# A change to a kernel

A Trainium2 kernel in raw Bass. Each change is traced through the code before it is run; then its result is given, and at the end why.

## The inputs

From the reference program:

~~~python
D_MODEL = 1024
BATCH = 1
SEQ = 512
DEPTH = 2
CHUNK = 64
Q_BLOCK = 128
EPS = 1e-6
GDN_WIDTH = D_MODEL // 2
GDN_HEAD_DIM = 128
GDN_HEADS = GDN_WIDTH // GDN_HEAD_DIM
CONV_K = 4
FOX_WIDTH = D_MODEL - GDN_WIDTH
FOX_HEAD_DIM = 64
FOX_HEADS = FOX_WIDTH // FOX_HEAD_DIM
MEM_TOKENS = 256
MEM_HEADS = 4
MEM_HEAD_DIM = D_MODEL // MEM_HEADS
PEER_HEADS = 8
PEER_KEYS = 128
PEER_EXPERTS = PEER_KEYS * PEER_KEYS
PEER_QDIM = 256
PEER_HALF = PEER_QDIM // 2
PEER_TOPK = 16
PEER_TOKEN_BLOCK = 128
IN_COLS = 3 * GDN_WIDTH + GDN_WIDTH + 2 * GDN_HEADS + 3 * FOX_WIDTH + FOX_HEADS
kernel_name = "hybrid_gdn_fox_peer_trunk"
_drawn_inputs = setup_inputs
def setup_inputs(seed: int = 0) -> dict:
    key = jax.random.key(seed)
    ks = jax.random.split(key, 26)
    nrm = jax.random.normal
    D = D_MODEL
    def gain(k, n):
        return 1.0 + 0.02 * nrm(k, (DEPTH, n), jnp.float32)
    dt = jnp.exp(jax.random.uniform(ks[5], (DEPTH, GDN_HEADS), jnp.float32,
                                    minval=np.log(1e-3), maxval=np.log(1e-1)))
    return {
        "x": nrm(ks[0], (BATCH, SEQ, D), jnp.float32),
        "mem": nrm(ks[1], (BATCH, MEM_TOKENS, D), jnp.float32),
        "mix_norm": gain(ks[2], D),
        "w_in": nrm(ks[3], (DEPTH, D, IN_COLS), jnp.float32) * D ** -0.5,
        "conv_w": nrm(ks[4], (DEPTH, CONV_K, 1, 3 * GDN_WIDTH), jnp.float32) * CONV_K ** -0.5,
        "a_log": jnp.log(jax.random.uniform(ks[6], (DEPTH, GDN_HEADS), jnp.float32, minval=1.0, maxval=16.0)),
        "dt_bias": dt + jnp.log(-jnp.expm1(-dt)),
        "gdn_out_norm": gain(ks[7], GDN_HEAD_DIM),
        "fox_q_norm": gain(ks[8], FOX_HEAD_DIM),
        "fox_k_norm": gain(ks[9], FOX_HEAD_DIM),
        "fox_f_bias": 2.0 + 0.5 * nrm(ks[10], (DEPTH, FOX_HEADS), jnp.float32),
        "w_out": nrm(ks[11], (DEPTH, D, D), jnp.float32) * D ** -0.5,
        "xattn_norm": gain(ks[12], D),
        "mem_norm": gain(ks[13], D),
        "w_mq": nrm(ks[14], (DEPTH, D, D), jnp.float32) * D ** -0.5,
        "w_mkv": nrm(ks[15], (DEPTH, D, 2 * D), jnp.float32) * D ** -0.5,
        "mq_norm": gain(ks[16], MEM_HEAD_DIM),
        "mk_norm": gain(ks[17], MEM_HEAD_DIM),
        "w_mo": nrm(ks[18], (DEPTH, D, D), jnp.float32) * D ** -0.5,
        "ffn_norm": gain(ks[19], D),
        "w_pq": nrm(ks[20], (DEPTH, D, PEER_HEADS * PEER_QDIM), jnp.float32) * D ** -0.5,
        "sub_keys": nrm(ks[21], (DEPTH, 2, PEER_HEADS, PEER_KEYS, PEER_HALF), jnp.float32) * PEER_HALF ** -0.5,
        "expert_u": nrm(ks[22], (DEPTH, PEER_EXPERTS, D), jnp.float32) * D ** -0.5,
        "expert_v": nrm(ks[23], (DEPTH, PEER_EXPERTS, D), jnp.float32) * PEER_HEADS ** -0.5,
    }
def setup_inputs(seed=0):
    import zlib
    import numpy as np
    out = dict(_drawn_inputs(seed))
    spreads = {}
    factors = {'xattn_norm': 3.627, 'mem_norm': 3.042, 'mq_norm': 3.55, 'mk_norm': 3.547}
    for name, (base, spread) in spreads.items():
        noise = np.random.default_rng([zlib.crc32(name.encode()), seed]).standard_normal(out[name].shape)
        drawn = base * np.exp(spread * noise) if base else spread * noise
        out[name] = __import__('jax').numpy.asarray(drawn.astype(out[name].dtype))
    for name, factor in factors.items():
        out[name] = (out[name] * factor).astype(out[name].dtype)
    return out
~~~

## The kernel

This version passes the check below. Parts that the changes do not touch are left out, as marked.

~~~python
import concourse.bass as bass
import numpy as np
from concourse import mybir
from contextlib import ExitStack
P = 128
D = 1024
SEQ = 512
DEPTH = 2
NT = SEQ // P
DC = D // P
CH = 64
GH = 4
FH = 8
FD = 64
MEM = 256
MT = MEM // P
MH = 4
PH = 8
TOPK = 16
CONV_K = 4
NEXP_HI = 128
EPS = 1e-6
# ... lines 23 to 30 stand in the diff
                  ("fox_q", 1), ("fox_k", 1), ("mq", 2), ("mk", 2), ("dt", GH), ("a_log", GH), ("f_bias", FH)):
    PC[_name] = _at
# ... lines 33 to 35 left out
CC = {}
# ... lines 37 to 42 left out
def constants():
# ... lines 44 to 58 left out
    put("iota", np.broadcast_to(b, (P, P)))
    put("bias", np.broadcast_to(np.array([EPS, np.log(P ** -0.5), np.log(FD ** -0.5), 0.0]), (P, 4)))
    return c
# ... lines 62 to 68 stand in the diff
            return ctx.enter_context(nc.sbuf_tensor(name, shape, dt))
# ... lines 70 to 82 stand in the diff
        blk64 = cst[:, CC["blk64"]:CC["blk64"] + P]
# ... lines 84 to 87 left out
        iota = cst[:, CC["iota"]:CC["iota"] + P]
# ... lines 89 to 92 left out
        def sel(h, rows):
# ... lines 94 to 108 stand in the diff
        def over(v, n):
            b = v.shape[1]
# ... lines 111 to 131 stand in the diff
        u_tok = conv[:, 4:8, :]
        w_T = conv[:, 8:12, :]
        o_T = kbg
# ... lines 135 to 142 stand in the diff
        la = stats[:, 96:112]
# ... lines 144 to 149 left out
        glast = sb("glast", [P, GH, SEQ // CH])
# ... lines 151 to 188 stand in the diff
        w_free = [sem("w_free0"), sem("w_free1")]
        layer_left, cleared, layer_entered = sem("layer_left"), sem("cleared"), sem("layer_entered")
        local = []
        def lsem(name):
            s = sem(name)
            local.append(s)
            return s
        stage_done = lsem("stage_done")
# ... lines 197 to 210 left out
        chunk_done, state_ready, o_stored = lsem("chunk_done"), lsem("state_ready"), lsem("o_stored")
        att_done, max_ready, exp_ready, prob_ready = lsem("att_done"), lsem("max_ready"), lsem("exp_ready"), lsem("prob_ready")
        pt_done, pt_stored, pv_done, o_ready = lsem("pt_done"), lsem("pt_stored"), lsem("pv_done"), lsem("o_ready")
        ot_done, ot_stored = lsem("ot_done"), lsem("ot_stored")
        gemm_done, added = lsem("gemm_done"), lsem("added")
        xg_done, xg_stored = lsem("xg_done"), lsem("xg_stored")
# ... lines 217 to 229 stand in the diff
        def stage_end(eng, l, k):
            eng.drain().then_inc(stage_done, 1)
            eng.wait_ge(stage_done, 4 * (k + 1))
        def layer_end(eng, l):
            eng.sem_inc(layer_left, 1)
# ... lines 235 to 238 left out
        def _(sp):
            sp.dma_start(X[:], x.rearrange("(t p) d -> p t d", p=P)).then_inc(x_loaded, 16)
            with nc.sync.Fori(0, DEPTH) as l:
                w_layer = weights[bass.ds(l, 1)].rearrange("l q s p n -> (l q) s p n")
                with nc.sync.Fori(0, N_PAIRS) as q:
                    for s in range(2):
# ... lines 245 to 270 stand in the diff
            sp.wait_ge(out_stored, 16)
        @block.tensor
        def _(pe):
            mm = nc.tensor.matmul
# ... lines 275 to 302 left out
            def sums(base, items, src_mat, n=SEQ):
                for i, mat in enumerate(items):
# ... lines 305 to 308 left out
                    mm(PS[:, k % 4, 0:n], mat, src_mat[:, k % 2, 0:n], start=True, stop=True).then_inc(ss_done, 1)
            pe.wait_ge(const_loaded, 16)
# ... lines 311 to 318 stand in the diff
                    for s in range(2):
# ... lines 320 to 357 left out
                for t in range(NT):
# ... lines 359 to 361 left out
                    ts = slice(t * P, (t + 1) * P)
                    for h in range(GH):
                        hs = slice(h * P, (h + 1) * P)
# ... lines 365 to 378 left out
                def level_product(k):
# ... lines 380 to 384 left out
                    for h in range(GH):
                        hs = slice(h * P, (h + 1) * P)
# ... lines 387 to 391 left out
                for k in range(4, 4 * LEVELS):
# ... lines 393 to 397 left out
                    for h in range(GH):
                        hs = slice(h * P, (h + 1) * P)
                        last = mm(PS[:, 2 + k % 2, hs], Dinv[:, t, hs], tmp[:, 2 + k % 2, hs], start=True, stop=True)
                    if k < 4 * (LEVELS - 1):
                        for h in range(GH):
                            hs = slice(h * P, (h + 1) * P)
# ... lines 404 to 406 left out
                for t in range(NT):
                    for h in range(GH):
                        hs = slice(h * P, (h + 1) * P)
# ... lines 410 to 413 left out
                for n in range(SEQ // CH):
# ... lines 415 to 420 left out
                    for h in range(GH):
                        hs = slice(h * P, (h + 1) * P)
# ... lines 423 to 538 left out
                for q in range(2):
                    for s in range(2):
                        weights_ready(l, PAIR_PQ + q, s)
                        for m in range(4):
                            if q:
# ... lines 544 to 590 stand in the diff
        def _(act):
# ... lines 592 to 612 left out
            with nc.scalar.Fori(0, DEPTH) as l:
                act.dma_start(par[:], params[bass.ds(l, 1)].rearrange("l p n -> (l p) n")).then_inc(par_loaded, 16)
# ... lines 615 to 620 stand in the diff
                with nc.scalar.Fori(0, 3) as q:
                    for b in range(8):
                        act.wait_ge(proj_done, q * 8 + b + 1)
                        fn(raw[:, bass.ds(q * 8 + b, 1), 3:RW].rearrange("p o n -> p (o n)"), PS[:, b, :], ACT.Copy).then_inc(raw_stored, 1)
# ... lines 625 to 725 left out
                for i in range(NT * MH):
# ... lines 727 to 735 left out
                    fn(yT[:, 2 * h:2 * h + 2, t * P:(t + 1) * P], PS[:, 4 + i % 2, 0:MEM].rearrange("p (e n) -> p e n", n=P),
                       ACT.Copy).then_inc(ot_stored, 1)
                stage_end(act, l, S_XATT)
                stage_end(act, l, S_OUT2)
                rstd(2 * NT + MT, X, NT)
                stage_end(act, l, S_NORM3)
# ... lines 742 to 770 stand in the diff
        def _(dve):
# ... lines 772 to 789 left out
            def add_residual(base):
                for s in range(2):
                    for t in range(NT):
                        dve.wait_ge(gemm_done, base + s * NT + t + 1)
                        xs = X[:, t, s * 512:(s + 1) * 512]
                        v.tensor_tensor(xs, PS[:, s * NT + t, :], xs, ALU.add)
            def norm_items(base, items, apply, buf):
# ... lines 797 to 803 left out
                for i in range(n):
                    if i + 1 < n:
                        square(i + 1)
                    dve.wait_ge(rs_ready, base + i + 1)
                    apply(i, base + i)
            dve.wait_ge(const_loaded, 16)
# ... lines 810 to 817 stand in the diff
                with v.Fori(0, 12) as m:
# ... lines 819 to 903 left out
                for n in range(SEQ // CH):
# ... lines 905 to 911 left out
                    for h in range(GH):
                        hs = slice(h * P, (h + 1) * P)
# ... lines 914 to 954 left out
                def x_square(i):
                    k = 20 + i
                    src = (qx if i < MH else kx)[:, 2 * (i % MH):2 * (i % MH) + 2, :]
# ... lines 958 to 979 left out
                for i in range(NT * MH):
# ... lines 981 to 983 left out
                    v.tensor_scalar(nmax[:, i:i + 1], nmax[:, i:i + 1], (2 * P) ** -0.5, None, ALU.mult).then_inc(max_ready, 1)
                    mem_normalise(i)
                stage_end(dve, l, S_XATT)
                add_residual(8)
# ... lines 988 to 993 stand in the diff
                    dve.drain()
                    v.match_replace(scratch, best_v[:, 0:8], values, NEG)
                    v.max_index(best_i[:, 0:8], best_v[:, 0:8], values)
                    dve.drain()
                    v.max(best_v[:, 8:16], scratch)
# ... lines 999 to 1007 stand in the diff
                        v.tensor_tensor(cand.rearrange("p (a b) -> p a b", b=TOPK), along(top[:, 2 * h, :], TOPK),
                                        over(top[:, 2 * h + 1, :], TOPK), ALU.add)
# ... lines 1010 to 1017 left out
                    v.tensor_tensor(picked[:, 2, :].rearrange("p (h k) -> p h k", k=TOPK), best[:],
                                    best[:, :, 0:1].to_broadcast([P, PH, TOPK]), ALU.subtract)
                    dve.drain().then_inc(gate_diff, 1)
# ... lines 1021 to 1027 stand in the diff
                            v.tensor_tensor(hot[:, h * TOPK:(h + 1) * TOPK, :], hot[:, h * TOPK:(h + 1) * TOPK, :],
                                            over(topf[:, 2 * h + side, :], TOPK), ALU.mult)
# ... lines 1030 to 1036 left out
                    v.reciprocal(rinv[:, 0:PH], rsum[:, 0:PH])
                    dve.drain()
# ... lines 1039 to 1068 stand in the diff
        def _(pool):
# ... lines 1070 to 1075 stand in the diff
                stage_end(pool, l, S_PREP)
                stage_end(pool, l, S_GATES)
# ... lines 1078 to 1097 left out
                for k in range(4 * LEVELS):
# ... lines 1099 to 1104 left out
                    g.tensor_tensor(tmp[:, k % 2, :].rearrange("p (h n) -> p h n", n=P),
                                    A[:, t, :].rearrange("p (h n) -> p h n", n=P), over(level(k // 4), GH), ALU.mult).then_inc(lev_ready, 1)
# ... lines 1107 to 1109 left out
                pool.dma_start(memx[:], mem.rearrange("(t p) d -> p t d", p=P)).then_inc(mem_loaded, 16)
                for k in (S_OUT1, S_NORM2, S_XPROJ, S_XNORM, S_XATT, S_OUT2, S_NORM3):
# ... lines 1112 to 1118 stand in the diff
                for s in local:
                    pool.sem_clear(s)
                pool.sem_inc(cleared, 1)
def kernel(**inputs):
# ... lines 1123 to 1131 left out
    for l in range(DEPTH):
        w = a["w_in"][l]
        small = _np.zeros((D, 512), w.dtype)
# ... lines 1135 to 1142 left out
        conv = a["conv_w"][l][:, 0, :].reshape(CONV_K, 12, P).transpose(2, 1, 0).reshape(P, 12 * CONV_K)
# ... lines 1144 to 1163 left out
~~~

## The check

Each version is built for the chip and then run in the instruction-level simulator with its race detector on. The run must end, and the outputs must be finite and agree with the reference within bounds. A version can fail by a data race, a semaphore race, a deadlock, NaN or inf, wrong values, a read of memory that it has not written, or a refusal by the build. The simulator fills memory that was never written with NaN and refuses most reads of bytes that still belong to an earlier tile.

## Change 1, to the kernel above

~~~diff
--- before.py
+++ after.py
@@ -23,8 +23,12 @@
 N_PAIRS = 11
 PAIR_VS, PAIR_OUT, PAIR_MQ, PAIR_MK, PAIR_MV, PAIR_MO, PAIR_PQ = 3, 4, 5, 6, 7, 8, 9
 NEG = -1e30
-GRP = 8
-TOK_STEP = 8
+HOT = 4
+HOTS = P // HOT
+SAVED = 64
+U_PER_T = SAVED // NT
+U_SPREAD = 4
+QUAD = 4
 PC = {}
 _at = 0
 for _name, _n in (("mix", DC), ("xattn", DC), ("mem", DC), ("ffn", DC), ("conv", 12 * CONV_K), ("gdn_out", 1),
@@ -62,7 +66,9 @@
 def trunk_kernel(nc, x, mem, weights, params, consts, keys, expert_u, expert_v, out):
     f32, u32 = mybir.dt.float32, mybir.dt.uint32
     ALU, ACT, AX = mybir.AluOpType, mybir.ActivationFunctionType, mybir.AxisListType
+    f32r = mybir.dt.float32r
     gates_dram = nc.dram_tensor("gates_dram", (NEXP_HI, P, SEQ), f32, kind="Internal").ap()
+    acts_dram = nc.dram_tensor("acts_dram", (SAVED, P, SEQ), f32, kind="Internal").ap()
     ctx = ExitStack()
     with ctx:
         def sb(name, shape, dt=f32):
@@ -70,13 +76,15 @@
         def sem(name):
             return ctx.enter_context(nc.semaphore(name))
         X = sb("X", [P, NT, D])
-        hT = sb("hT", [P, DC, SEQ])
-        wring = sb("wring", [P, 2, DC, 512])
         cst = sb("cst", [P, NCONST])
         par = sb("par", [P, NPAR])
         stats = sb("stats", [P, 256])
-        ARENA = 32700
-        arena = sb("arena", [P, ARENA])
+        ARENA = 45100
+        WRING = ARENA - 2 * DC * 512
+        HT = WRING - DC * SEQ
+        base = nc.sbuf_base
+        assert base % 32 == 0
+        sb("arena", [P, ARENA])
         PS = ctx.enter_context(nc.psum_tensor("PS", [P, 8, 512], f32))
         ident = cst[:, CC["ident"]:CC["ident"] + P]
         ones = cst[:, CC["ones"]:CC["ones"] + P]
@@ -94,15 +102,12 @@
             return ident[0:rows, h:h + 1].to_broadcast([rows, P])
         def pcol(name, i=0):
             return par[:, PC[name] + i:PC[name] + i + 1]
-        def area(offset, *dims):
+        def area(name, offset, *dims, dt=f32):
             n = int(np.prod(dims))
-            assert offset + n <= ARENA, (offset, dims)
-            v = arena[:, offset:offset + n]
-            if len(dims) == 2:
-                v = v.rearrange("p (a b) -> p a b", b=dims[1])
-            elif len(dims) == 3:
-                v = v.rearrange("p (a b c) -> p a b c", b=dims[1], c=dims[2])
-            return v
+            assert offset + n <= ARENA, (name, offset, dims)
+            return nc.alloc_sbuf_tensor_at(name, [P, *dims], dt, offset=base + 4 * offset)
+        def area_r(name, offset, *dims):
+            return area(name, offset, *dims, dt=f32r)
         def along(v, n):
             a = v.shape[1]
             return v.rearrange("p (a o) -> p a o", o=1).to_broadcast([P, a, n])
@@ -111,21 +116,23 @@
             return v.rearrange("p (o b) -> p o b", o=1).to_broadcast([P, n, b])
         def heads(bank):
             return PS[:, bank, :].rearrange("p (h n) -> p h n", n=P)
-        hn = area(ARENA - 3 * D, 2, D)
-        junk = area(ARENA - D, D)
+        hT = area("hT", HT, DC, SEQ)
+        wring = area("wring", WRING, 2, DC, 512)
+        hn = area("hn", HT - 3 * D, 2, D)
+        junk = area("junk", HT - D, D)
         RW = SEQ + CONV_K - 1
-        raw = area(0, 24, RW)
+        raw = area("raw", 0, 24, RW)
         o = 24 * RW
-        conv = area(o, 12, SEQ); o += 12 * SEQ
-        fox_v = area(o, NT, 512); o += NT * 512
-        gb = area(o, GH, SEQ); o += GH * SEQ
-        qk_t = area(o, NT, 512); o += NT * 512
-        qd = area(o, GH, SEQ); o += GH * SEQ
-        tmp = area(o, 8, 512); o += 8 * 512
-        small = area(o, NT, 16); o += NT * 16
-        kbg = area(0, NT, 512)
-        kd = area(NT * 512, NT, 512)
-        vb = area(2 * NT * 512, NT, 512)
+        conv = area("conv", o, 12, SEQ); o += 12 * SEQ
+        fox_v = area("fox_v", o, NT, 512); o += NT * 512
+        gb = area("gb", o, GH, SEQ); o += GH * SEQ
+        qk_t = area("qk_t", o, NT, 512); o += NT * 512
+        qd = area("qd", o, GH, SEQ); o += GH * SEQ
+        tmp = area("tmp", o, 8, 512); o += 8 * 512
+        small = area("small", o, NT, 16); o += NT * 16
+        kbg = area("kbg", 0, NT, 512)
+        kd = area("kd", NT * 512, NT, 512)
+        vb = area("vb", 2 * NT * 512, NT, 512)
         A = hT[:, 0:4, :]
         Dinv = hT[:, 4:8, :]
         Einv = gb
@@ -135,8 +142,8 @@
         yT = hT
         state = tmp[:, 0:2, :]
         v_new = tmp[:, 2:4, :]
-        row_T = area(o, SEQ); o += SEQ
-        crow_T = area(o, SEQ); o += SEQ
+        row_T = area("row_T", o, SEQ); o += SEQ
+        crow_T = area("crow_T", o, SEQ); o += SEQ
         ss_col = stats[:, 0:14]
         rstd_col = stats[:, 14:28]
         soft = stats[:, 32:96].rearrange("p (t n) -> p t n", n=16)
@@ -151,38 +158,41 @@
         nmax = sb("nmax", [P, 32])
         rsum = sb("rsum", [P, 32])
         rinv = sb("rinv", [P, 32])
-        memx = area(0, MT, D)
-        memT = area(2048, DC, MEM)
-        qx = area(4096, DC, SEQ)
-        kx = area(8192, DC, MEM)
-        vx = area(10240, MT, D)
-        xtmp = area(12288, 8, 512)
-        qp = area(0, 16, SEQ)
-        gstage = area(8192, NEXP_HI, P)
-        po = 8192 + NEXP_HI * P
-        keys_sb = area(po, 16, P)
-        scores = area(po + 2048, 16, P)
-        rest = area(po + 4096, 4, P)
-        cand = area(po + 4608, 2 * P)
-        cand2 = area(po + 4864, 2 * P)
-        po += 5120
+        memx = area("memx", 0, MT, D)
+        memT = area("memT", 2048, DC, MEM)
+        qx = area("qx", 4096, DC, SEQ)
+        kx = area("kx", 8192, DC, MEM)
+        vx = area("vx", 10240, MT, D)
+        xtmp = area("xtmp", 12288, 8, 512)
+        h_hi, h_lo = area_r("h_hi", 0, DC, SEQ), area_r("h_lo", 4096, DC, SEQ)
+        qp = area("qp", 8192, 16, SEQ)
+        keys_sb = area("keys_sb", 16384, 16, P)
+        scores = area("scores", 18432, NT, 16 * P)
+        hotA = area("hotA", 8192, 2, HOT * P)
+        hotB = area("hotB", 9216, 2, HOT * P)
+        u_raw = area("u_raw", 10240, 2, DC * P)
+        u_hi, u_lo = area_r("u_hi", 12288, 2, DC * P), area_r("u_lo", 14336, 2, DC * P)
+        act_ring = area("act_ring", 16384, 2, SEQ)
+        picked = area("picked", 17408, 3, P)
+        digitf = area("digitf", 17792, 2, P)
+        digits = area("digits", 18048, 2, P, dt=u32)
+        gstage = area("gstage", 26624, NEXP_HI, P)
+        rest = area("rest", 43008, 4, P)
+        cand = area("cand", 43520, 2 * P)
+        cand2 = area("cand2", 43776, 2 * P)
+        v_raw = area("v_raw", 8192, 2, D)
+        v_hi, v_lo = area_r("v_hi", 17408, 2 * QUAD, D), area_r("v_lo", 25600, 2 * QUAD, D)
+        g_hi, g_lo = area_r("g_hi", 33792, 2 * QUAD, SEQ), area_r("g_lo", 37888, 2 * QUAD, SEQ)
+        gate_ring = area("gate_ring", 41984, 2, SEQ)
+        saved_ring = area("saved_ring", 43008, 2, SEQ)
+        wt_ring = area("wt_ring", 44032, 2, SEQ)
         top = sb("top", [P, 16, TOPK])
         topi = sb("topi", [P, 16, TOPK], u32)
         topf = sb("topf", [P, 16, TOPK])
         best = sb("best", [P, PH, TOPK])
         besti = sb("besti", [P, PH, TOPK], u32)
-        onehot = scores
-        picked = area(po, 3, P)
-        digitf = area(po + 3 * P, 2, P)
-        digits = area(po + 5 * P, 2, P).bitcast(u32)
-        u_ring = area(0, 4, DC, P)
-        v_grp = area(4096, GRP, D)
-        w_grp = area(4096 + GRP * D, GRP, SEQ)
-        g_ring = area(4096 + GRP * D + GRP * SEQ, 4, SEQ)
-        act_ring = area(4096 + GRP * D + (GRP + 4) * SEQ, 2, SEQ)
         pickT = sb("pickT", [P, 3, P])
-        hotA = area(po + 7 * P, 2, 4 * P)
-        hotB = area(po + 15 * P, 2, 4 * P)
+        hot_cols = sb("hot_cols", [P, 2, HOT])
         x_loaded, const_loaded, out_stored = sem("x_loaded"), sem("const_loaded"), sem("out_stored")
         par_loaded, mem_loaded, keys_loaded = sem("par_loaded"), sem("mem_loaded"), sem("keys_loaded")
         w_loaded = [sem("w_loaded0"), sem("w_loaded1")]
@@ -217,13 +227,18 @@
         sc_done, sc_stored = lsem("sc_done"), lsem("sc_stored")
         gate_diff, gate_exp, picks_ready, pickT_done, pickT_stored = (lsem("gate_diff"), lsem("gate_exp"), lsem("picks_ready"),
                                                                       lsem("pickT_done"), lsem("pickT_stored"))
-        hot_ready, spread_done, spread_stored = lsem("hot_ready"), lsem("spread_done"), lsem("spread_stored")
+        h_parts = lsem("h_parts")
+        hotA_ready, hotB_ready, spread_done, spread_stored = lsem("hotA_ready"), lsem("hotB_ready"), lsem("spread_done"), lsem("spread_stored")
         gates_out = lsem("gates_out")
-        u_loaded = [lsem(f"u_loaded{i}") for i in range(4)]
-        g_loaded = [lsem(f"g_loaded{i}") for i in range(4)]
-        v_loaded = lsem("v_loaded")
-        u_free, g_free, v_free = lsem("u_free"), lsem("g_free"), lsem("v_free")
-        act_done, gelu_done, gated = lsem("act_done"), lsem("gelu_done"), lsem("gated")
+        act_saved = [lsem("act_saved0"), lsem("act_saved1")]
+        u_loaded = [lsem("u_loaded0"), lsem("u_loaded1")]
+        v_loaded = [lsem("v_loaded0"), lsem("v_loaded1")]
+        gate_loaded = [lsem("gate_loaded0"), lsem("gate_loaded1")]
+        saved_loaded = [lsem("saved_loaded0"), lsem("saved_loaded1")]
+        uhi_ready, ulo_ready, vhi_ready, vlo_ready = lsem("uhi_ready"), lsem("ulo_ready"), lsem("vhi_ready"), lsem("vlo_ready")
+        act_done, gelu_done, wt_ready, whi_ready, wlo_ready = (lsem("act_done"), lsem("gelu_done"), lsem("wt_ready"),
+                                                               lsem("whi_ready"), lsem("wlo_ready"))
+        half_free = [lsem("saved_half_free"), lsem("fresh_half_free")]
         y_done, y_added = lsem("y_done"), lsem("y_added")
         (S_NORM1, S_PROJ, S_PREP, S_GATES, S_KQ, S_INV, S_UW, S_SCAN, S_ONORM, S_FOX, S_OUT1, S_NORM2, S_XPROJ, S_XNORM,
          S_XATT, S_OUT2, S_NORM3, S_PQ, S_PICK, S_PEER) = range(20)
@@ -245,26 +260,30 @@
                         sp.wait_ge(w_free[s], l * N_PAIRS + q + 1)
                         sp.dma_start(wring[:, s].rearrange("p c n -> p (c n)"),
                                      w_layer[bass.ds(q, 1), s].rearrange("q p n -> (q p) n")).then_inc(w_loaded[s], 16)
-                for t in range(NT):
-                    sp.wait_ge(spread_stored, 2 + (t + 1) * (2 * P // TOK_STEP))
-                    for i in range(0, NEXP_HI, 32):
-                        sp.dma_start(gates_dram[i:i + 32, :, t * P:(t + 1) * P].rearrange("i j t -> j i t"),
-                                     gstage[:, i:i + 32, :]).then_inc(gates_out, 16)
-                sp.wait_ge(stage_done, 4 * (S_PICK + 1))
-                sp.wait_ge(gates_out, NT * 64)
                 u_layer = expert_u[bass.ds(l, 1)].rearrange("l i p n -> (l i) p n")
                 v_layer = expert_v[bass.ds(l, 1)].rearrange("l (i p) n -> p (l i) n", p=P)
-                with nc.sync.Fori(0, NEXP_HI // GRP) as g:
-                    for r in range(GRP):
-                        if r == 1:
-                            sp.wait_ge(v_free, g + 1)
-                            sp.dma_start(v_grp[:], v_layer[:, bass.ds(g * GRP, GRP), :]).then_inc(v_loaded, 16)
-                        sp.wait_ge(u_free, g * GRP + r + 1)
-                        sp.dma_start(u_ring[:, r % 4].rearrange("p c n -> p (c n)"),
-                                     u_layer[bass.ds(g * GRP + r, 1)].rearrange("i p n -> (i p) n")).then_inc(u_loaded[r % 4], 16)
-                        sp.wait_ge(g_free, g * GRP + r + 1)
-                        sp.dma_start(g_ring[:, r % 4],
-                                     gates_dram[bass.ds(g * GRP + r, 1)].rearrange("i p n -> (i p) n")).then_inc(g_loaded[r % 4], 16)
+                def load_u(n, slot):
+                    sp.wait_ge(uhi_ready, n + 1)
+                    sp.wait_ge(ulo_ready, n + 1)
+                    sp.dma_start(u_raw[:, slot], u_layer[bass.ds(n, 1)].rearrange("i p n -> (i p) n")).then_inc(u_loaded[slot], 16)
+                sp.wait_ge(stage_done, 4 * (S_PQ + 1))
+                with nc.sync.Fori(0, SAVED // 2) as j:
+                    for slot in range(2):
+                        load_u(j * 2 + slot, slot)
+                sp.wait_ge(stage_done, 4 * (S_PICK + 1))
+                with nc.sync.Fori(0, SAVED // QUAD) as g:
+                    for k in range(2 * QUAD):
+                        fresh, r, slot = k // QUAD, k % QUAD, k % 2
+                        if not fresh:
+                            load_u(g * QUAD + (SAVED + r), r % 2)
+                        tile = g * QUAD + (SAVED * fresh + r)
+                        sp.wait_ge(vhi_ready, g * (2 * QUAD) + k + 1)
+                        sp.wait_ge(vlo_ready, g * (2 * QUAD) + k + 1)
+                        sp.dma_start(v_raw[:, slot], v_layer[:, bass.ds(tile, 1), :].rearrange("p o n -> p (o n)")).then_inc(v_loaded[slot], 16)
+                        sp.wait_ge(wt_ready, g * (2 * QUAD) + k + 1)
+                        sp.dma_start(gate_ring[:, slot], gates_dram[bass.ds(tile, 1)].rearrange("i p n -> (i p) n")).then_inc(gate_loaded[slot], 16)
+                        if not fresh:
+                            sp.dma_start(saved_ring[:, slot], acts_dram[bass.ds(tile, 1)].rearrange("i p n -> (i p) n")).then_inc(saved_loaded[slot], 16)
                 sp.wait_ge(stage_done, 4 * (S_PEER + 1))
                 layer_end(sp, l)
             sp.dma_start(out.rearrange("(t p) d -> p t d", p=P), X[:]).then_inc(out_stored, 16)
@@ -311,8 +330,10 @@
             for s in range(2):
                 pe.sem_inc(w_free[s], 1)
             with nc.tensor.Fori(0, DEPTH) as l:
-                pe.sem_inc(v_free, 1)
-                pe.sem_inc(u_free, 4)
+                pe.sem_inc(act_done, 2)
+                pe.sem_inc(spread_done, 2)
+                pe.sem_inc(half_free[0], 1)
+                pe.sem_inc(half_free[1], 1)
                 norm_transposes(0, NT)
                 stage_end(pe, l, S_NORM1)
                 with nc.tensor.Fori(0, 3) as q:
@@ -544,47 +565,69 @@
                                 pe.wait_ge(xg_stored, 20 + s * 4 + m + 1)
                             channel_tile(s * 4 + m, s, m, hT, SEQ, xg_done)
                         pe.drain().then_inc(w_free[s], 1)
+                pe.wait_ge(keys_loaded, l * 16 + 16)
+                pe.wait_ge(xg_stored, 36)
+                for t in range(NT):
+                    if t >= 2:
+                        pe.wait_ge(sc_stored, t - 1)
+                    for k in range(16):
+                        last = mm(PS[:, 4 * (t % 2) + k // 4, (k % 4) * P:(k % 4 + 1) * P], qp[:, k, t * P:(t + 1) * P], keys_sb[:, k, :],
+                                  start=True, stop=True)
+                    last.then_inc(sc_done, 1)
                 stage_end(pe, l, S_PQ)
-                for t in range(NT):
-                    if t == 0:
-                        pe.wait_ge(keys_loaded, l * 16 + 16)
-                    for k in range(16):
-                        last = mm(PS[:, k // 4, (k % 4) * P:(k % 4 + 1) * P], qp[:, k, t * P:(t + 1) * P], keys_sb[:, k, :], start=True, stop=True)
-                    last.then_inc(sc_done, 1)
+                def parts_product(bank_ap, a_hi, a_lo, b_hi, b_lo, first, final):
+                    mm(bank_ap, a_hi, b_hi, start=first, stop=False)
+                    mm(bank_ap, a_hi, b_lo, start=False, stop=False)
+                    return mm(bank_ap, a_lo, b_hi, start=False, stop=final)
+                def expert_acts(n, slot):
+                    pe.wait_ge(uhi_ready, n + 3)
+                    pe.wait_ge(ulo_ready, n + 3)
+                    pe.wait_ge(gelu_done, n + 1)
+                    for c in range(DC):
+                        cs = slice(c * P, (c + 1) * P)
+                        last = parts_product(PS[:, slot, :], u_hi[:, slot, cs], u_lo[:, slot, cs], h_hi[:, c, :], h_lo[:, c, :],
+                                             c == 0, c == DC - 1)
+                    last.then_inc(act_done, 1)
+                for t in range(NT):
+                    with nc.tensor.Fori(0, (U_PER_T - U_SPREAD) // 2) as j:
+                        for slot in range(2):
+                            expert_acts(j * 2 + (t * U_PER_T + slot), slot)
                     pe.wait_ge(picks_ready, t + 1)
                     for k in range(3):
                         last = nc.tensor.transpose(PS[:, 4, k * P:(k + 1) * P], picked[:, k, :], ident)
                     last.then_inc(pickT_done, 1)
-                    with nc.tensor.Fori(0, P // TOK_STEP) as j:
-                        for half in range(2):
-                            n = t * (2 * P // TOK_STEP)
-                            pe.wait_ge(hot_ready, n + j * 2 + half + 1)
-                            pe.wait_ge(spread_stored, n + j * 2 + half + 1)
-                            for e in range(4):
-                                es = slice(e * P, (e + 1) * P)
-                                last = mm(PS[:, 5 + half, es], hotB[:, half, es], hotA[:, half, es], start=True, stop=True)
-                            last.then_inc(spread_done, 1)
-                    pe.wait_ge(sc_stored, t + 1)
+                    with nc.tensor.Fori(0, U_SPREAD // 2) as j:
+                        for slot in range(2):
+                            expert_acts(j * 2 + ((t + 1) * U_PER_T - U_SPREAD + slot), slot)
+                            for m in range(HOTS // U_SPREAD):
+                                step = j * (2 * HOTS // U_SPREAD) + (t * HOTS + slot * (HOTS // U_SPREAD) + m)
+                                pe.wait_ge(hotA_ready, step + 1)
+                                pe.wait_ge(hotB_ready, step + 1)
+                                pe.wait_ge(spread_stored, step + 1)
+                                for e in range(HOT):
+                                    es = slice(e * P, (e + 1) * P)
+                                    last = mm(PS[:, 5 + m % 2, es], hotB[:, m % 2, es], hotA[:, m % 2, es], start=True, stop=True)
+                                last.then_inc(spread_done, 1)
                 stage_end(pe, l, S_PICK)
-                with nc.tensor.Fori(0, NEXP_HI // GRP) as g:
-                    for r in range(GRP):
-                        pe.wait_ge(u_loaded[r % 4], g * 32 + 16 * (r // 4) + 16)
-                        pe.wait_ge(gelu_done, g * GRP + r + 1)
-                        for c in range(DC):
-                            last = mm(PS[:, r % 2, :], u_ring[:, r % 4, c, :], hT[:, c, :], start=c == 0, stop=c == DC - 1)
-                        last.then_inc(act_done, 1)
-                        pe.drain().then_inc(u_free, 1)
-                    pe.wait_ge(v_loaded, g * 16 + 16)
-                    for i in range(2 * NT):
-                        t, half = i // 2, i % 2
-                        pe.wait_ge(y_added, g * 8 + i + 1)
-                        for r in range(GRP):
-                            if i == 0:
-                                pe.wait_ge(gated, g * GRP + r + 1)
-                            last = mm(PS[:, 2 + i % 2, :], w_grp[:, r, t * P:(t + 1) * P], v_grp[:, r, half * 512:(half + 1) * 512],
-                                      start=r == 0, stop=r == GRP - 1)
-                        last.then_inc(y_done, 1)
-                    pe.drain().then_inc(v_free, 1)
+                with nc.tensor.Fori(0, SAVED // QUAD) as g:
+                    for r in range(QUAD):
+                        expert_acts(g * QUAD + (SAVED + r), r % 2)
+                    for fresh in range(2):
+                        for i in range(2 * NT):
+                            t, half = i // 2, i % 2
+                            pe.wait_ge(y_added, g * (4 * NT) + fresh * 2 * NT + i + 1)
+                            for r in range(QUAD):
+                                k = fresh * QUAD + r
+                                if i == 0:
+                                    pe.wait_ge(vhi_ready, g * (2 * QUAD) + k + 3)
+                                    pe.wait_ge(vlo_ready, g * (2 * QUAD) + k + 3)
+                                    pe.wait_ge(whi_ready, g * (2 * QUAD) + k + 1)
+                                    pe.wait_ge(wlo_ready, g * (2 * QUAD) + k + 1)
+                                ts, hs = slice(t * P, (t + 1) * P), slice(half * 512, (half + 1) * 512)
+                                last = parts_product(PS[:, 2 + i % 4, :], g_hi[:, k, ts], g_lo[:, k, ts], v_hi[:, k, hs], v_lo[:, k, hs],
+                                                     r == 0, r == QUAD - 1)
+                            last.then_inc(y_done, 1)
+                        pe.drain().then_inc(half_free[fresh], 1)
                 stage_end(pe, l, S_PEER)
                 layer_end(pe, l)
         @block.scalar
@@ -615,6 +658,8 @@
                 act.wait_ge(par_loaded, l * 16 + 16)
                 act.sem_inc(raw_stored, 8)
                 act.sem_inc(gelu_done, 2)
+                act.sem_inc(uhi_ready, 2)
+                act.sem_inc(vhi_ready, 2)
                 act.sem_inc(spread_stored, 2)
                 rstd(0, X, NT)
                 stage_end(act, l, S_NORM1)
@@ -742,29 +787,101 @@
                 for b in range(16):
                     act.wait_ge(xg_done, 20 + b + 1)
                     fn(qp[:, b, :], PS[:, b % 8, :], ACT.Copy).then_inc(xg_stored, 1)
+                    if b < DC:
+                        fn(h_hi[:, b, :], hT[:, b, :], ACT.Copy).then_inc(h_parts, 1)
+                for t in range(NT):
+                    act.wait_ge(sc_done, t + 1)
+                    fn(scores[:, t, :], PS[:, 4 * (t % 2):4 * (t % 2) + 4, :].rearrange("p b n -> p (b n)"), ACT.Copy).then_inc(sc_stored, 1)
                 stage_end(act, l, S_PQ)
-                for t in range(NT):
-                    act.wait_ge(sc_done, t + 1)
-                    fn(scores[:, :, :].rearrange("p k n -> p (k n)"), PS[:, 0:4, :].rearrange("p b n -> p (b n)"), ACT.Copy).then_inc(sc_stored, 1)
+                def split_u(n, half_n, slot):
+                    act.wait_ge(u_loaded[slot], half_n * 16 + 16)
+                    act.wait_ge(act_done, n + 1)
+                    fn(u_hi[:, slot, :], u_raw[:, slot, :], ACT.Copy).then_inc(uhi_ready, 1)
+                def gelu(n, slot):
+                    act.wait_ge(act_done, n + 3)
+                    fn(act_ring[:, slot, :], PS[:, slot, :], ACT.Gelu_apprx_tanh).then_inc(gelu_done, 1)
+                def gelu_saved(n, half_n, slot, first=False):
+                    if not first:
+                        act.wait_ge(act_saved[slot], half_n * 16)
+                    gelu(n, slot)
+                    act.wait_ge(gelu_done, n + 3)
+                    act.dma_start(acts_dram[bass.ds(n, 1)].rearrange("i p n -> (i p) n"), act_ring[:, slot]).then_inc(act_saved[slot], 16)
+                def acts_pair(j, first=False, second=False):
+                    split_u(j * 2, j, 0)
+                    if not first:
+                        gelu_saved(j * 2 - 1, j - 1, 1, second)
+                    split_u(j * 2 + 1, j, 1)
+                    gelu_saved(j * 2, j, 0, first)
+                for t in range(NT):
+                    j0 = t * U_PER_T // 2
+                    pairs = (U_PER_T - U_SPREAD) // 2
+                    if t == 0:
+                        acts_pair(0, first=True)
+                        acts_pair(1, second=True)
+                    with nc.scalar.Fori(2 if t == 0 else 0, pairs) as j:
+                        acts_pair(j + j0)
                     act.wait_ge(gate_diff, t + 1)
                     fn(picked[:, 2, :], picked[:, 2, :], ACT.Exp).then_inc(gate_exp, 1)
                     act.wait_ge(pickT_done, t + 1)
                     fn(pickT[:, :, :].rearrange("p k n -> p (k n)"), PS[:, 4, 0:3 * P], ACT.Copy).then_inc(pickT_stored, 1)
                     if t:
                         act.wait_ge(gates_out, 64 * t)
-                    with nc.scalar.Fori(0, P // TOK_STEP) as j:
-                        for half in range(2):
-                            n = t * (2 * P // TOK_STEP)
-                            act.wait_ge(spread_done, n + j * 2 + half + 1)
-                            fn(gstage[:, :, bass.ds(j * TOK_STEP + half * 4, 4)],
-                               PS[:, 5 + half, :].rearrange("p (e i) -> p i e", i=P), ACT.Copy).then_inc(spread_stored, 1)
+                    with nc.scalar.Fori(0, U_SPREAD // 2) as j:
+                        for slot in range(2):
+                            jj = j + (j0 + pairs)
+                            if slot == 0:
+                                split_u(jj * 2, jj, 0)
+                                gelu_saved(jj * 2 - 1, jj - 1, 1)
+                            else:
+                                split_u(jj * 2 + 1, jj, 1)
+                                gelu_saved(jj * 2, jj, 0)
+                            for m in range(HOTS // U_SPREAD):
+                                step = j * (2 * HOTS // U_SPREAD) + (slot * (HOTS // U_SPREAD) + m)
+                                act.wait_ge(spread_done, step + (t * HOTS + 3))
+                                fn(gstage[:, :, bass.ds(step * HOT, HOT)],
+                                   PS[:, 5 + m % 2, :].rearrange("p (e i) -> p i e", i=P), ACT.Copy).then_inc(spread_stored, 1)
+                    act.wait_ge(spread_stored, 2 + (t + 1) * HOTS)
+                    for i in range(0, NEXP_HI, 32):
+                        act.dma_start(gates_dram[i:i + 32, :, t * P:(t + 1) * P].rearrange("i j t -> j i t"),
+                                      gstage[:, i:i + 32, :]).then_inc(gates_out, 16)
+                gelu_saved(SAVED - 1, SAVED // 2 - 1, 1)
+                act.wait_ge(gates_out, 64 * NT)
+                for slot in range(2):
+                    act.wait_ge(act_saved[slot], 16 * SAVED // 2)
                 stage_end(act, l, S_PICK)
-                with nc.scalar.Fori(0, NEXP_HI // GRP) as g:
-                    for r in range(GRP):
-                        act.wait_ge(act_done, g * GRP + r + 1)
-                        act.wait_ge(gated, g * GRP + r - 1) if False else None
-                        act.wait_ge(g_free, g * GRP + r + 3)
-                        fn(act_ring[:, r % 2, :], PS[:, r % 2, :], ACT.Gelu_apprx_tanh).then_inc(gelu_done, 1)
+                with nc.scalar.Fori(0, SAVED // QUAD) as g:
+                    def split_v(k):
+                        act.wait_ge(v_loaded[k % 2], g * (16 * QUAD) + 16 * (k // 2) + 16)
+                        act.wait_ge(half_free[k // QUAD], g + 1)
+                        fn(v_hi[:, k, :], v_raw[:, k % 2, :], ACT.Copy).then_inc(vhi_ready, 1)
+                    def split_w(k):
+                        act.wait_ge(wt_ready, g * (2 * QUAD) + k + 3)
+                        act.wait_ge(half_free[k // QUAD], g + 1)
+                        fn(g_hi[:, k, :], wt_ring[:, k % 2, :], ACT.Copy).then_inc(whi_ready, 1)
+                    def split_fresh_u(r):
+                        split_u(g * QUAD + (SAVED + r), g * (QUAD // 2) + (SAVED + r) // 2, r % 2)
+                    def gelu_fresh(r):
+                        act.wait_ge(wt_ready, g * (2 * QUAD) + (QUAD + r + 1 if r >= 2 else r + 1))
+                        gelu(g * QUAD + (SAVED + r), r % 2)
+                    split_fresh_u(0)
+                    split_fresh_u(1)
+                    for k in range(QUAD):
+                        split_v(k)
+                        split_w(k)
+                    gelu_fresh(0)
+                    split_fresh_u(2)
+                    split_v(4)
+                    gelu_fresh(1)
+                    split_fresh_u(3)
+                    split_w(4)
+                    split_v(5)
+                    split_w(5)
+                    gelu_fresh(2)
+                    split_v(6)
+                    split_w(6)
+                    gelu_fresh(3)
+                    split_v(7)
+                    split_w(7)
                 stage_end(act, l, S_PEER)
                 layer_end(act, l)
         @block.vector
@@ -810,8 +927,8 @@
             dve.wait_ge(x_loaded, 16)
             with nc.vector.Fori(0, DEPTH) as l:
                 dve.wait_ge(par_loaded, l * 16 + 16)
-                dve.sem_inc(y_added, 2)
-                dve.sem_inc(g_free, 4)
+                dve.sem_inc(y_added, 4)
+                dve.sem_inc(wt_ready, 2)
                 norm(0, X, NT, "mix", hT)
                 stage_end(dve, l, S_NORM1)
                 dve.wait_ge(pad_zeroed, 1)
@@ -988,6 +1105,9 @@
                 stage_end(dve, l, S_OUT2)
                 norm(2 * NT + MT, X, NT, "ffn", hT)
                 stage_end(dve, l, S_NORM3)
+                for c in range(DC):
+                    dve.wait_ge(h_parts, c + 1)
+                    v.tensor_tensor(h_lo[:, c, :], hT[:, c, :], h_hi[:, c, :].bitcast(f32), ALU.subtract)
                 stage_end(dve, l, S_PQ)
                 def top16(values, scratch, best_v, best_i):
                     v.max(best_v[:, 0:8], values)
@@ -999,9 +1119,8 @@
                     dve.drain()
                     v.max_index(best_i[:, 8:16], best_v[:, 8:16], scratch)
                 for t in range(NT):
-                    dve.wait_ge(sc_stored, t + 1)
                     for k in range(16):
-                        top16(scores[:, k, :], rest[:, k % 4, :], top[:, k, :], topi[:, k, :])
+                        top16(scores[:, t, k * P:(k + 1) * P], rest[:, k % 4, :], top[:, k, :], topi[:, k, :])
                     dve.drain()
                     v.tensor_copy(topf[:], topi[:])
                     for h in range(PH):
@@ -1021,7 +1140,7 @@
                     v.tensor_copy(digitf[:], digits[:])
                     dve.drain()
                     for side in range(2):
-                        hot = onehot.rearrange("p a b -> p (a b)").rearrange("p (k a) -> p k a", a=TOPK)
+                        hot = scores[:, t, :].rearrange("p (k a) -> p k a", a=TOPK)
                         v.tensor_tensor(hot, along(digitf[:, side, :], TOPK), over(iota[:, 0:TOPK], P), ALU.is_equal)
                         dve.drain()
                         for h in range(PH):
@@ -1039,30 +1158,40 @@
                     v.tensor_tensor(gate, gate, along(rinv[:, 0:PH], TOPK), ALU.mult)
                     dve.drain().then_inc(picks_ready, 1)
                     dve.wait_ge(pickT_stored, t + 1)
-                    with v.Fori(0, P // TOK_STEP) as j:
+                    with v.Fori(0, HOTS // 2) as j:
                         for half in range(2):
-                            n = t * (2 * P // TOK_STEP)
-                            dve.wait_ge(spread_stored, n + j * 2 + half + 1)
-                            for e in range(4):
-                                es = slice(e * P, (e + 1) * P)
-                                tok = j * TOK_STEP + half * 4 + e
-                                v.tensor_scalar(hotA[:, half, es], iota, pickT[:, 0, bass.ds(tok, 1)], pickT[:, 2, bass.ds(tok, 1)],
-                                                ALU.is_equal, ALU.mult)
-                                last = v.tensor_scalar(hotB[:, half, es], iota, pickT[:, 1, bass.ds(tok, 1)], None, ALU.is_equal)
-                            dve.drain().then_inc(hot_ready, 1)
+                            dve.wait_ge(spread_done, j * 2 + (t * HOTS + half + 1))
+                            for e in range(HOT):
+                                tok = j * (2 * HOT) + (half * HOT + e)
+                                last = v.tensor_scalar(hotA[:, half, e * P:(e + 1) * P], iota, pickT[:, 0, bass.ds(tok, 1)],
+                                                       pickT[:, 2, bass.ds(tok, 1)], ALU.is_equal, ALU.mult)
+                            dve.drain().then_inc(hotA_ready, 1)
                 stage_end(dve, l, S_PICK)
-                with v.Fori(0, NEXP_HI // GRP) as g:
-                    for r in range(GRP):
-                        dve.wait_ge(gelu_done, g * GRP + r + 3)
-                        dve.wait_ge(g_loaded[r % 4], g * 32 + 16 * (r // 4) + 16)
-                        v.tensor_tensor(w_grp[:, r, :], act_ring[:, r % 2, :], g_ring[:, r % 4, :], ALU.mult)
-                        dve.drain().then_inc(g_free, 1)
-                        dve.sem_inc(gated, 1)
-                    for i in range(2 * NT):
-                        t, half = i // 2, i % 2
-                        dve.wait_ge(y_done, g * 8 + i + 1)
+                with v.Fori(0, SAVED // QUAD) as g:
+                    def gated_acts(k):
+                        fresh, r, slot = k // QUAD, k % QUAD, k % 2
+                        dve.wait_ge(gate_loaded[slot], g * (16 * QUAD) + 16 * (k // 2) + 16)
+                        if fresh:
+                            dve.wait_ge(gelu_done, g * QUAD + (SAVED + r + 3))
+                        else:
+                            dve.wait_ge(saved_loaded[slot], g * (8 * QUAD) + 16 * (r // 2) + 16)
+                        if k >= 2:
+                            dve.wait_ge(whi_ready, g * (2 * QUAD) + k - 1)
+                        src = act_ring if fresh else saved_ring
+                        v.tensor_tensor(wt_ring[:, slot, :], src[:, slot, :], gate_ring[:, slot, :], ALU.mult).then_inc(wt_ready, 1)
+                    def low_part(k):
+                        dve.wait_ge(whi_ready, g * (2 * QUAD) + k + 1)
+                        v.tensor_tensor(g_lo[:, k, :], wt_ring[:, k % 2, :], g_hi[:, k, :].bitcast(f32), ALU.subtract).then_inc(wlo_ready, 1)
+                    gated_acts(0)
+                    for k in range(1, 2 * QUAD):
+                        gated_acts(k)
+                        low_part(k - 1)
+                    low_part(2 * QUAD - 1)
+                    for i in range(4 * NT):
+                        t, half = (i % (2 * NT)) // 2, i % 2
+                        dve.wait_ge(y_done, g * (4 * NT) + i + 1)
                         xs = X[:, t, half * 512:(half + 1) * 512]
-                        v.tensor_tensor(xs, PS[:, 2 + i % 2, :], xs, ALU.add).then_inc(y_added, 1)
+                        v.tensor_tensor(xs, PS[:, 2 + i % 4, :], xs, ALU.add).then_inc(y_added, 1)
                 stage_end(dve, l, S_PEER)
                 layer_end(dve, l)
         @block.gpsimd
@@ -1070,6 +1199,8 @@
             g = nc.gpsimd
             pool.wait_ge(const_loaded, 16)
             with g.Fori(0, DEPTH) as l:
+                pool.sem_inc(ulo_ready, 2)
+                pool.sem_inc(vlo_ready, 2)
                 stage_end(pool, l, S_NORM1)
                 g.memset(raw[:, 0:12, 0:CONV_K - 1], 0.0).then_inc(pad_zeroed, 1)
                 stage_end(pool, l, S_PROJ)
@@ -1112,7 +1243,38 @@
                     stage_end(pool, l, k)
                 pool.dma_start(keys_sb.rearrange("p k n -> p (k n)"), keys[bass.ds(l, 1)].rearrange("l p n -> (l p) n")).then_inc(keys_loaded, 16)
                 stage_end(pool, l, S_PQ)
+                def split_u(n, slot):
+                    pool.wait_ge(uhi_ready, n + 3)
+                    g.tensor_tensor(u_lo[:, slot, :], u_raw[:, slot, :], u_hi[:, slot, :].bitcast(f32), ALU.subtract).then_inc(ulo_ready, 1)
+                for t in range(NT):
+                    with g.Fori(0, (U_PER_T - U_SPREAD) // 2) as j:
+                        for slot in range(2):
+                            split_u(j * 2 + (t * U_PER_T + slot), slot)
+                    pool.wait_ge(pickT_stored, t + 1)
+                    with g.Fori(0, U_SPREAD // 2) as j:
+                        for slot in range(2):
+                            split_u(j * 2 + ((t + 1) * U_PER_T - U_SPREAD + slot), slot)
+                            for m in range(HOTS // U_SPREAD):
+                                step = j * (2 * HOTS // U_SPREAD) + (slot * (HOTS // U_SPREAD) + m)
+                                pool.wait_ge(spread_done, step + (t * HOTS + 1))
+                                g.tensor_copy(hot_cols[:, m % 2, :], pickT[:, 1, bass.ds(step * HOT, HOT)])
+                                pool.drain()
+                                for e in range(HOT):
+                                    g.tensor_scalar(hotB[:, m % 2, e * P:(e + 1) * P], iota, hot_cols[:, m % 2, e:e + 1], None, ALU.is_equal)
+                                pool.drain().then_inc(hotB_ready, 1)
                 stage_end(pool, l, S_PICK)
+                with g.Fori(0, SAVED // QUAD) as q:
+                    def split_v(k):
+                        pool.wait_ge(vhi_ready, q * (2 * QUAD) + k + 3)
+                        g.tensor_tensor(v_lo[:, k, :], v_raw[:, k % 2, :], v_hi[:, k, :].bitcast(f32), ALU.subtract).then_inc(vlo_ready, 1)
+                    for r in range(QUAD):
+                        split_u(q * QUAD + (SAVED + r), r % 2)
+                        if r:
+                            split_v(r if r > 1 else 0)
+                        if r == 1:
+                            split_v(1)
+                    for k in range(QUAD, 2 * QUAD):
+                        split_v(k)
                 stage_end(pool, l, S_PEER)
                 pool.wait_ge(layer_left, 4 * l + 4)
                 pool.sem_inc(layer_entered, 1)
~~~

### Trace

1. Hunk list.
- Constants: HOT=4, HOTS=32, SAVED=64, U_PER_T=16, U_SPREAD=4, QUAD=4.
- DRAM `acts_dram` is added. `hT` and `wring` move into an arena of 45100 words, and `area` now makes named tensors at fixed addresses, some of them f32r.
- The layout is redrawn for PQ, PICK and PEER; `hot_cols` is added.
- New semaphores replace `u_free`, `g_free`, `v_free`, `gated` and others.
- SP: u loads in PICK, then u/v/gate/saved loads in PEER; gate stores leave SP.
- PE: scores move into PQ (banks 0-7), u products into banks 0-1, spread 5-6, y 2-5.
- ACT: hi parts, gelu, stores of acts and gates. DVE: `h_lo`, `hotA`, gating, low parts, adds. Pool: `u_lo`, `v_lo`, `hotB`.

2. Space. The old `hT` (16384 B), `wring` (32768) and arena (130800) make 179952 B; the new arena is 180400. Adding `hot_cols`, 32 B, growth is 480 B. Constant widths are left out, so the total cannot be formed.

3. Overlays. WRING=36908 and HT=32812. The early layout ends at 24*515=12360, +6144, +2048*4, +4096, +64, +1024 = 31880, below HT. `hn` moves from 29628 to 29740 and meets the same tensors of the early layout as before. In PICK, `gstage` is 26624..43008, over `hT` and `wring`. Are those still read? The last readers are the PQ products and `h_lo`, both before `stage_end(..., S_PQ)`; SP loads only 11 pairs per layer, all consumed by then. `u_raw/u_hi/u_lo` (10240..16384) lie on `qp`, and `act_ring` on `keys_sb`; SP waits `4 * (S_PQ + 1)`, and the score products precede that. In PEER, `v_lo` (25600..33792) lies on `gstage`; `act.wait_ge(gates_out, 64 * NT)` precedes the stage end. `wt_ring` ends at 45056. No live overlap.

4. Names and views. `area` returns a tensor where it returned a view. `cand.rearrange` and `keys_sb.rearrange` now act on it, and some uses are left out. The printed lines do not settle whether every such use accepts it; this remains a small build risk.

5. f32r operands. Every f32r tensor is written by an ACT copy or an elementwise subtract, and every f32r matmul has both operands f32r. Subtractions read the hi part through `.bitcast(f32)`. The products hi·hi + hi·lo + lo·hi drop only lo·lo. `start` is set only on the first product of a bank (c==0 or r==0); outputs are 512 columns, one bank. Pool touches no PSUM. GpSimd and Vector operands lie on the same partitions.

6. PQ scores. t=0 uses banks 0-3 after `xg_stored` 36 = 20+16. t=1 uses banks 4-7. t=2 waits `sc_stored` 1, so t=0 is copied; t=3 waits 2. The four copies precede ACT's S_PQ end, so DVE may drop its old `sc_stored` wait. `h_lo` chunk c waits `h_parts` c+1.

7. u ring in PICK. `uhi_ready`, `ulo_ready`, `act_done` and `gelu_done` begin at 2. Load n waits for n+1, meaning n-2 is split on both sides. `split_u` n waits `u_loaded` (n//2)*16+16 and `act_done` n+1, so product n-2 has finished with `u_hi`. Pool waits `uhi_ready` n+3. PE waits both n+3 and `gelu_done` n+1, so bank n%2 is drained. `u_lo` reuse is covered through ACT's wait.

8. ACT order. Pair 0: split 0, split 1, gelu 0. Pair 1: split 2 (product 0), gelu 1, split 3 (product 1), gelu 2. Product 2 needs gelu 0, and product 3 gelu 1; both are earlier. Save n waits slot count (n//2)*16: gelu 2 waits 16, gelu 1 skips a zero wait. Main loop t=0 ends with split 11, gelu 10. Product 11 needs gelu 9. t=1 starts at j0=8: split 16 and gelu 15. The end is gelu 63 with wait 31*16. Could a store read `act_ring` early? `act.wait_ge(gelu_done, n + 3)` stands before it.

9. Spread. PE reaches `picks_ready` after product 11; ACT reaches `gate_diff` after gelu 10; pool reaches `pickT_stored` after `u_lo` 11. No cycle. Product 12 needs split 12, low 12 and gelu 10. Steps run j*16+slot*8+m, 0..31 per t. `spread_stored` begins at 2, so step+1 means step-2 is copied; DVE's and pool's `spread_done` waits protect `hotA` and `hotB` likewise; ACT's step+3 means this step. Step 31 writes `gstage` tokens 124..127. The next t waits `gates_out` 64*t. `hot_cols` is fenced by `pool.drain()` before its use. `pickT` is overwritten only after PE's next transposes, which follow the last spread and both hot-ready waits.

10. PEER counts. Per g, each slot has four v loads and four gate loads (64 = 16*QUAD) and two saved loads (32 = 8*QUAD), matching the waits. Fresh u: half index 32+2g+r//2, right. `wt_ready` begins at 2: SP's +k+1 means gating k-2 is done; `split_w`'s +k+3 means gating k. `gelu_fresh(0)` at g waits 8g+1, the previous group's k=6; r=2 waits 8g+7, this group's k=4. Both are the last readers of that `act_ring` slot.

11. Does PEER deadlock at g=0? ACT splits u64, u65, then v/w 0-3. v2 needs low 0, v3 low 1; pool does u64, u65, v0, v1 before waiting for u66. DVE gates 0-3 need only their gate and saved loads and whi two back, and gate 4 cannot run before gelu 64. ACT runs gelu 64, split u66; pool then does u66, v2, which releases v4. Gelu 65 and split u67 release pool's v3 and so v5. `split_w(4)` needs gating 4, already free; gating 5 needs gelu 65; gelu 66 needs gating 4; gating 6 and 7 follow gelu 66 and 67. Products 66 and 67 need gelu 64 and 65. Nothing cycles.

12. At g=7, `half_free[0]`>=8 means the saved half of g=6 is finished (initial 1). DVE has left its gating for g=6 and performs the 16 adds, so PE can finish. y bank reuse: `y_added` begins at 4, index-4 added. X is re-read eight adds later; PE's wait through `y_added` and `y_done` has completed the earlier add. At g=15 the counts end at 128 tiles.

13. `low_part(k-2)` is followed by `gated_acts(k)` on the same `wt_ring` slot: a read before a write on VectorE. The Trainium skill calls that queue strict FIFO, and says the next op starts after the flush in the ordinary case; its stale-data warning concerns read-after-write. The wt value itself reaches `low_part` through ACT's `whi_ready`, so that read-after-write is ordered.

14. Layer end. All DMA semaphores are waited to their full count before S_PEER, `act_saved` at 512 and `gates_out` at 256, so the clears follow them. Each new counter has one incrementing engine or DMA stream. The DRAM reads in PEER follow S_PICK.

15. Weighing: no certain fault was found. The riskiest new access is SP's reload of `u_raw`/`v_raw` beneath two splitters, closed by the paired `uhi_ready`/`ulo_ready` and `vhi_ready`/`vlo_ready` waits. Residual risk is a build objection to the tensor handles or f32r operands. The forecast is a pass.

Verdict before the run: it passes the check (chance of passing: 73 in 100).

### Result

The version was refused by the build.

~~~text
AssertionError: SBUF tensor hT_49 offset=172784 not aligned to 32
  line 1323, in kernel: trunk_kernel(nc, *args, out)
  line 119, in trunk_kernel: hT = area("hT", HT, DC, SEQ)
  line 108, in area: return nc.alloc_sbuf_tensor_at(name, [P, *dims], dt, offset=base + 4 * offset)
~~~

## Trying a fix

The build places `hT` at byte 172784 and wants a multiple of 32. `HT` is 45100 - 8192 - 4096 = 32812 words, 131248 bytes, so `base` is 41536, which is 1298 * 32. But 131248 leaves 16 over 32: offsets must be multiples of 8 words, and the changed line `ARENA = 45100` leaves 4. `wring`, `hn` and `junk` inherit the slip; the other offsets are multiples of 8. The aligned end of `wt_ring`, 44032 + 1024 = 45056, suffices as size and mends all four. The same helper holds a second fault, step 4's open risk: the old `area` returned a slice of `arena`, the new one a bare tensor handle. Instructions take access patterns, and `junk` is passed whole. Taking `[:]` in the `return` restores that for every name at once.

~~~diff
--- before.py
+++ after.py
@@ -80,5 +80,5 @@
         par = sb("par", [P, NPAR])
         stats = sb("stats", [P, 256])
-        ARENA = 45100
+        ARENA = 45056
         WRING = ARENA - 2 * DC * 512
         HT = WRING - DC * SEQ
@@ -106,5 +106,5 @@
             n = int(np.prod(dims))
             assert offset + n <= ARENA, (name, offset, dims)
-            return nc.alloc_sbuf_tensor_at(name, [P, *dims], dt, offset=base + 4 * offset)
+            return nc.alloc_sbuf_tensor_at(name, [P, *dims], dt, offset=base + 4 * offset)[:]
         def area_r(name, offset, *dims):
             return area(name, offset, *dims, dt=f32r)
~~~

`WRING` becomes 36864, `HT` 32768, `hn` 29696 and `junk` 31744, all multiples of 8 words; `crow_T` still ends below `HT`, and `wt_ring` ends exactly at the arena's limit. `[:]` changes no address, and slices, `.rearrange` and `.bitcast` already worked on such views. The arena shrinks by 176 bytes. What is left is the space total, whose widths are partly left out, the f32r operands and the many new waits. A pass is more likely than not. Chance of passing: 77 in 100.

The patched version failed with a data race.

~~~text
RaceCondition: Single-core race (core 0)
WRITE(wt_ring_97) without proper synchronization with prior op READ(wt_ring_97) which is DVE instruction #1614, but this WRITE is only synchronized with DVE instructions through #1612.
Prior Instruction I-8904 : DVE TensorTensor wait:S[whi_ready]>=R[DVE_tmp_8901] out=[dt.float32r@g_lo_94_set:[[4096, 128], [1, 512]]] in=[dt.float32@wt_ring_97_set:[[1024, 128], [1, 512]], dt.float32@g_hi_93_set:[[4096, 128], [1, 512]]] op=AluOpType.subtract  update:S[wlo_ready]++1
Current Instruction I-8912 : DVE TensorTensor wait:S[whi_ready]>=R[DVE_tmp_8901] out=[dt.float32@wt_ring_97_set:[[1024, 128], [1, 512]]] in=[dt.float32@saved_ring_96_set:[[1024, 128], [1, 512]], dt.float32@gate_ring_95_set:[[1024, 128], [1, 512]]] op=AluOpType.mult  update:S[wt_ready]++1
~~~

### A second try, on top of the first

The first two faults are gone: the build succeeds and the run reaches PEER. One that they hid now shows. The prior DVE instruction, #1614, is a `low_part` that reads `wt_ring`; the current one is a saved-half `gated_acts` that writes it, covered only through #1612. In the code `low_part(k - 2)` stands directly before `gated_acts(k)`, on the same slot. The latter waits for `whi_ready` k - 1, which shows that ACT has finished reading, but nothing shows that DVE's own subtract has. Step 13 took queue order as enough; the check wants a completion. The subtract's own `wlo_ready` supplies it: it starts at 0, so k - 1 in the group counts `low_part(k - 2)`. For k = 0 and 1, `y_done` already covers it, since PE waits for all `wlo_ready`. The other ring reuses printed in PEER have such a wait.

~~~diff
--- before.py
+++ after.py
@@ -1178,4 +1178,5 @@
                         if k >= 2:
                             dve.wait_ge(whi_ready, g * (2 * QUAD) + k - 1)
+                            dve.wait_ge(wlo_ready, g * (2 * QUAD) + k - 1)
                         src = act_ring if fresh else saved_ring
                         v.tensor_tensor(wt_ring[:, slot, :], src[:, slot, :], gate_ring[:, slot, :], ALU.mult).then_inc(wt_ready, 1)
~~~

After `low_part(k - 2)` the count of `wlo_ready` is 8g + k - 1, exactly what the new wait asks, so the read has completed before slot k % 2 is overwritten. That subtract stands earlier in DVE's own stream, so no cycle arises, and later increments come after the wait. The fault appeared in PEER, so later PEER accesses, the second layer and the final values are still untested; their counts recount cleanly. A pass is likely. Chance of passing: 85 in 100.

The patched version passed the check.

The pass confirms the set of patches under the check; the patched version was not run on a chip. The added wait cures the reported race and gives up `gated_acts(k)` issuing before `low_part(k - 2)` has completed. The `whi_ready` wait kept above it is implied, as it was before the patch: `low_part(k - 2)` already waits for the same value. "The same helper holds a second fault" rested on left-out lines that would pass `junk` whole; no printed run tested `[:]` alone, so "The first two faults are gone" is proven for the placement only.

## Why change 1 failed

The allocator's own rule decides the build: a tensor that `alloc_sbuf_tensor_at` places must start at a multiple of 32 bytes. Before the change these names were views into one `arena` tensor or separate `sb` allocations, so no hand-computed offset reached that rule.

The race has another rule. For the race detector, a DVE instruction that only writes bytes which an earlier instruction reads needs something between the two that shows the read completed, such as a wait on its semaphore or, within one engine, a `drain()`, also when both stand in DVE's queue. The old code multiplied into `w_grp`, a tensor that DVE itself never read back, and had no `low_part`. The change brought both the low part and a two-slot ring that DVE reads and rewrites.

On a chip. The build refuses this version, so no program exists and nothing reaches a chip.

The trace in hindsight. Step 3 computed "WRING=36908 and HT=32812" and tested only overlap; it never took the offsets modulo 8 words, though `assert base % 32 == 0` printed the divisor. Step 15 put the residual build risk only in "the tensor handles or f32r operands", so it left out the placement that the build refused.

Step 4 left open whether handles serve as views. The patched version takes `[:]`; whether handles alone would have failed is not shown.

Step 13 closed the `wt_ring` reuse, a read by `low_part(k-2)` before the write by `gated_acts(k)`, on issue order and the flush. The Trainium skill's page on VectorE calls that flush a start-to-start gap, not a data-visibility fence, and says that a next op which is not held starts earlier. So the step closed on too little, and the second run reported exactly this pair. What a chip would do with the pair was not run.

To carry over. When a change replaces views of one tensor by tensors placed at computed SBUF offsets, reduce each distinct byte offset modulo 32, including those derived by subtraction from the arena's end; an aligned base proves nothing about them. When one engine reads a ring slot and then rewrites it, look for a wait on that read's completion or a drain of the engine between the two: queue order alone did not satisfy the race detector.
